# A change to a kernel

A Trainium2 kernel in Tile for eight cores. Each change is traced through the code before it is run; then its result is given, and at the end why.

## The inputs

From the reference program:

~~~python
D_MODEL = 2048
BATCH = 1
SEQ = 256
DEPTH = 1
GRID_W = 64
NA_HEAD_DIM = 64
NA_WIDTH = D_MODEL // 2
NA_HEADS = NA_WIDTH // NA_HEAD_DIM
NA_WIN_ROWS = 8
NA_WIN_COLS = 16
HG_KEY_DIM = 128
HG_VAL_DIM = 128
HG_WIDTH = D_MODEL // 2
HG_HEADS = HG_WIDTH // HG_VAL_DIM
HG_KEY_WIDTH = HG_HEADS * HG_KEY_DIM
HG_CHUNK = 64
N_BRANCHES = 2
NORM_EPS = 1e-6
IN_COLS = 4 * NA_WIDTH + 3 * HG_KEY_WIDTH + 2 * HG_WIDTH + N_BRANCHES * D_MODEL
kernel_name = "hybrid_natten_hgrn2_gated_merge_encoder"
_drawn_inputs = setup_float32
def setup_float32(seed: int = 0) -> dict:
    key = jax.random.key(0)
    ks = jax.random.split(key, 11)
    f32 = jnp.float32
    nrm = lambda k, s: jax.random.normal(k, s, f32)
    x = nrm(ks[0], (BATCH, SEQ, D_MODEL))
    norm_pre_w = 1.0 + 0.02 * nrm(ks[1], (DEPTH, D_MODEL))
    w_in = nrm(ks[2], (DEPTH, D_MODEL, IN_COLS)) * D_MODEL ** -0.5
    b_gate = 0.02 * nrm(ks[3], (DEPTH, N_BRANCHES * D_MODEL))
    na_rel_bias = 0.1 * nrm(ks[4], (DEPTH, NA_HEADS, 2 * NA_WIN_ROWS - 1, 2 * NA_WIN_COLS - 1))
    hg_lb_logits = 0.5 * nrm(ks[5], (DEPTH + 1, 2, HG_KEY_WIDTH))
    hg_norm_w = 1.0 + 0.02 * nrm(ks[6], (DEPTH, HG_WIDTH))
    w_branch = nrm(ks[7], (DEPTH, NA_WIDTH + HG_WIDTH, D_MODEL)) * NA_WIDTH ** -0.5
    w_out = nrm(ks[8], (DEPTH, D_MODEL, D_MODEL)) * D_MODEL ** -0.5
    norm_post_w = 1.0 + 0.02 * nrm(ks[9], (DEPTH, D_MODEL))
    return {"x": x, "norm_pre_w": norm_pre_w, "w_in": w_in, "b_gate": b_gate,
            "na_rel_bias": na_rel_bias, "hg_lb_logits": hg_lb_logits, "hg_norm_w": hg_norm_w,
            "w_branch": w_branch, "w_out": w_out, "norm_post_w": norm_post_w}
def setup_float32(seed=0):
    import zlib
    import numpy as np
    out = dict(_drawn_inputs(seed))
    spreads = {}
    factors = {'b_gate': 8.0, 'na_rel_bias': 12.269, 'hg_norm_w': 11.446, 'norm_post_w': 11.275}
    for name, (base, spread) in spreads.items():
        noise = np.random.default_rng([zlib.crc32(name.encode()), seed]).standard_normal(out[name].shape)
        drawn = base * np.exp(spread * noise) if base else spread * noise
        out[name] = __import__('jax').numpy.asarray(drawn.astype(out[name].dtype))
    for name, factor in factors.items():
        out[name] = (out[name] * factor).astype(out[name].dtype)
    return out
def setup_inputs():
    return {k: jnp.asarray(v).astype(jnp.bfloat16) for k, v in setup_float32(0).items()}
~~~

## The kernel

This version passes the check below.

~~~python
from contextlib import ExitStack
import concourse.bass as bass
import concourse.tile as tile
from concourse import mybir
BF = mybir.dt.bfloat16
F32 = mybir.dt.float32
I8 = mybir.dt.int8
ACT = mybir.ActivationFunctionType
ALU = mybir.AluOpType
AX = mybir.AxisListType
GROUP = [list(range(8))]
ALL8 = ("core_a", "core_b", "hbm")
T = 256
D = 2048
KC = 16
EPS = 1e-6
CLAMP = -40.0
def input_shard_spec():
    return {
        "na_rel_bias": (None, ALL8, None, None),
        "hg_lb_logits": (None, None, ALL8),
        "hg_norm_w": (None, ALL8),
        "w_branch": (None, None, ALL8),
        "w_out": (None, None, ALL8),
        "norm_post_w": (None, ALL8),
    }
def kernel(tc, ins, outs):
    nc = tc.nc
    V, S, G, PE, SP = nc.vector, nc.scalar, nc.gpsimd, nc.tensor, nc.sync
    x, w_in = ins["x"], ins["w_in"]
    out = outs[0]
    PSUM = bass.MemoryType.PSUM
    with tc.tile_pool(name="sb", bufs=1) as sb, tc.tile_pool(name="wk", bufs=2) as wk, tc.tile_pool(
        name="ps", bufs=4, space=PSUM
    ) as ps, ExitStack() as sched:
        ptx = ExitStack()
        ptp = ptx.enter_context(tc.tile_pool(name="pt", bufs=1, space=PSUM))
        def bank(dt=F32):
            return ps.tile([128, 512 if dt == F32 else 1024], dt, name="bank", tag="bank")
        def gbank():
            return pgp.tile([128, 512], F32, name="gbank", tag="gbank")
        def lbank():
            return plp.tile([128, 512], F32, name="lbank", tag="lbank")
        sched.enter_context(tc.manual_schedule())
        epst = sb.tile([128, 1], F32, name="epst")
        G.memset(epst[:], EPS)
        one1 = sb.tile([128, 1], F32, name="one1")
        G.memset(one1[:], 1.0)
        def rsqrt(dst, src, scale):
            S.activation(out=dst, in_=src, func=ACT.Ln, scale=scale, bias=epst[:, 0:1])
            S.activation(out=dst, in_=dst, func=ACT.Exp, scale=-0.5)
        zz = sb.tile([128, 512], BF, name="zz")
        V.memset(zz[:], 0.0)
        S.preload_act_table_set("natural_log_exp_and_others")
        xs = [sb.tile([128, D], BF, name=f"xs{tt}") for tt in range(2)]
        for tt in range(2):
            SP.dma_start(out=xs[tt][:], in_=x[0, tt * 128 : (tt + 1) * 128, :])
        pid = SP.partition_id()
        vpid = V.partition_id()
        vec = sb.tile([KC + 5, 128], BF, name="vec")
        S.dma_start(out=vec[0:KC, :], in_=ins["norm_pre_w"][0, :].rearrange("(k p) -> k p", p=128))
        S.dma_start(out=vec[KC : KC + 4, :], in_=ins["hg_lb_logits"][:, :, :].rearrange("l d p -> (l d) p"))
        S.dma_start(out=vec[KC + 4 : KC + 5, :], in_=ins["hg_norm_w"][:, :])
        def split(name, n):
            return [sb.tile([128, KC // 2, n], BF, name=f"{name}{h}") for h in range(2)]
        def of(t):
            return lambda k: t[k // 8][:, k % 8, :]
        def load_cols(t, base, parts=(0, 1)):
            n = t[0].shape[2]
            for h in parts:
                SP.dma_start(
                    out=t[h][:],
                    in_=w_in[0, h * 1024 : (h + 1) * 1024, bass.ds(pid * n + base, n)].rearrange("(k p) c -> p k c", p=128),
                )
        def load_full(t, src, order=(0, 1)):
            for h in order:
                SP.dma_start(out=t[h][:], in_=src[0, h * 1024 : (h + 1) * 1024, :].rearrange("(k p) c -> p k c", p=128))
        def hold(*tiles):
            for t in tiles:
                G.memset(t[:, 0, 0:1], 0.0)
        def load_sec(w, base):
            for j in range(4):
                SP.dma_start(
                    out=w[j][:],
                    in_=w_in[0, bass.ds((pid % 2) * 1024, 1024), bass.ds((pid // 2) * 1024 + (base + j * 256), 256)].rearrange("(k p) c -> p k c", p=128),
                )
        (t_hz,) = (split(n, 128) for n in ("w_hz",))
        w_hg = [sb.tile([128, 8, 256], BF, name=f"w_hg{j}") for j in range(4)]
        w_na = [sb.tile([128, 8, 256], BF, name=f"w_na{j}") for j in range(4)]
        t_ga, t_gb = w_hg[0:2], w_hg[2:4]
        t_wb, t_wo = (split(n, 256) for n in ("wb", "wo"))
        w_hz, w_ga, w_gb, wb, wo = (of(t) for t in (t_hz, t_ga, t_gb, t_wb, t_wo))
        load_sec(w_hg, 4096)
        load_sec(w_na, 0)
        ident = sb.tile([128, 128], BF, name="ident")
        G.memset(ident[:], 1.0)
        G.affine_select(out=ident[:], in_=ident[:], pattern=[[-1, 128]], compare_op=ALU.is_equal, fill=0.0, base=0, channel_multiplier=1)
        scs = sb.tile([128, 8], F32, name="scs")
        G.memset(scs[:], 1.0)
        G.memset(scs[:, 0:2], 0.125)
        scl = sb.tile([128, 1], F32, name="scl")
        V.tensor_copy(scl[:], scs[:, bass.ds(vpid, 1)])
        oEa = [sb.tile([128, 8, 128], BF, name=f"oEa{tt}") for tt in range(2)]
        oEb = sb.tile([128, 8, T], BF, name="oEb")
        yE = [[sb.tile([128, 8, 128], BF, name=f"yE{tt}{c}") for c in range(2)] for tt in range(2)]
        zE = [[sb.tile([128, 8, 128], BF, name=f"zE{tt}{n}") for n in range(2)] for tt in range(2)]
        sE = [sb.tile([128, 8, 2], BF, name=f"sE{tt}") for tt in range(2)]
        ra = sb.tile([128, 8, T], BF, name="ra")
        rah = sb.tile([128, 8, T], BF, name="rah")
        bufs = oEa + [oEb] + yE[0] + yE[1] + zE[0] + zE[1] + sE + [ra, rah]
        cc = sched.enter_context(tc.collective(replica_groups=GROUP, shared_outs=[t[:] for t in bufs], sems=len(bufs)))
        used = []
        def gather(dst, src, **pat):
            sem = cc.sems[len(used)]
            used.append(sem)
            inc = cc.remote_dma_broadcast_einops(dst, src, remote_sem=sem, **(pat or {"repeat": "R p f -> S p R f"}))
            cc.wait_inc(sem, inc, acquire=[dst])
        ones = sb.tile([128, 128], BF, name="ones")
        G.memset(ones[:], 1.0)
        onef = sb.tile([128, 128], F32, name="onef")
        G.memset(onef[:], 1.0)
        z16 = sb.tile([128, 2, 2, T], BF, name="z16")
        G.memset(z16[:], 0.0)
        lf1 = sb.tile([128, 2, 32], F32, name="lf1")
        lf2 = sb.tile([128, 2, 32], F32, name="lf2")
        G.memset(lf1[:], 0.0)
        G.memset(lf2[:], 0.0)
        qz = sb.tile([128, 2, T], BF, name="qz")
        G.memset(qz[:], 0.0)
        mf = sb.tile([128, 2, 2, 16], I8, name="mf")
        mb = sb.tile([128, 2, 2, 16], I8, name="mb")
        for m_, sgn in ((mf, 1), (mb, -1)):
            G.memset(m_[:], 1)
            for b in range(4):
                blk = m_[32 * b : 32 * b + 32, :, :, :]
                G.affine_select(out=blk, in_=blk, pattern=[[0, 2], [16 * sgn, 2], [sgn, 16]], compare_op=ALU.is_ge, fill=0.0, base=0, channel_multiplier=-sgn)
                if sgn == 1:
                    G.affine_select(out=blk, in_=blk, pattern=[[0, 2], [-16, 2], [0, 16]], compare_op=ALU.is_ge, fill=0.0, base=0, channel_multiplier=1)
                else:
                    G.affine_select(out=blk, in_=blk, pattern=[[0, 2], [16, 2], [0, 16]], compare_op=ALU.is_ge, fill=0.0, base=15, channel_multiplier=-1)
        flip = sb.tile([128, 128], BF, name="flip")
        G.memset(flip[:], 0.0)
        for p0 in (0, 64):
            G.memset(flip[p0 : p0 + 64, p0 : p0 + 64], 1.0)
            G.affine_select(out=flip[p0 : p0 + 64, p0 : p0 + 64], in_=flip[p0 : p0 + 64, p0 : p0 + 64], pattern=[[1, 64]], compare_op=ALU.is_equal, fill=0.0, base=-63, channel_multiplier=1)
        mk = sb.tile([128, 6, 64], BF, name="mk")
        G.memset(mk[:], 0.0)
        for p0 in (0, 64):
            lo, hi = mk[p0 : p0 + 64, :, 0:48], mk[p0 : p0 + 64, :, 16:64]
            G.affine_select(out=lo, in_=lo, pattern=[[0, 6], [1, 48]], compare_op=ALU.is_ge, fill=-1e30, base=-55, channel_multiplier=1)
            G.affine_select(out=hi, in_=hi, pattern=[[0, 6], [-1, 48]], compare_op=ALU.is_ge, fill=-1e30, base=54, channel_multiplier=-1)
        xT = sb.tile([128, KC, T], BF, name="xT")
        ss = sb.tile([128, 2, 4], F32, name="ss")
        rs = sb.tile([128, 2], F32, name="rs")
        vecf = sb.tile([128, KC + 5], F32, name="vecf")
        npwf = vecf
        pwm = bank()
        for _ in range(6):
            PE.matmul(pwm[:], lhsT=zz[:, 0:128], rhs=zz[:], start=True, stop=True)
        V.memset(ss[:], 0.0)
        junk = [sb.tile([128, D], BF, name=f"junk{tt}") for tt in range(2)]
        def sumsq(tt, j, c0, c1, c2):
            S.activation(out=junk[tt][:, c0:c1], in_=xs[tt][:, c0:c1], func=ACT.Square, accum_out=ss[:, tt, j : j + 1])
            V.scalar_tensor_tensor(out=junk[tt][:, c1:c2], in0=xs[tt][:, c1:c2], scalar=1.0, in1=xs[tt][:, c1:c2], op0=ALU.mult, op1=ALU.mult, accum_out=ss[:, tt, j + 1 : j + 2])
        pnw = bank(BF)
        sumsq(0, 0, 0, 1024, D)
        sumsq(1, 0, 0, 640, 1152)
        pts = [ptp.tile([128, 4, T], BF, name=f"pt{b}") for b in range(4)]
        def xpose(tt, b):
            for kk in range(4):
                k = b * 4 + kk
                PE.transpose(pts[b][:, kk, tt * 128 : tt * 128 + 128], xs[tt][:, k * 128 : (k + 1) * 128], ident[:])
        def xevac_v(b):
            V.tensor_tensor(out=xT[:, b * 4 : b * 4 + 4, :], in0=pts[b][:], in1=vecf[:, b * 4 : b * 4 + 4].unsqueeze(2).to_broadcast([128, 4, T]), op=ALU.mult)
        def xevac_s(b):
            for kk in range(4):
                k = b * 4 + kk
                S.activation(out=xT[:, k, :], in_=pts[b][:, kk, :], func=ACT.Copy, scale=vecf[:, k : k + 1])
        xTh = sb.tile([128, 8, T], BF, name="xTh")
        def xhalf(b):
            V.tensor_copy(xTh[:, b * 4 : b * 4 + 4, :], xT[:, bass.ds((vpid % 2) * 8 + b * 4, 4), :])
        for b in (0, 2, 1, 3):
            xpose(0, b)
        PE.transpose(pnw[:, 0 : KC + 5], vec[:], ident[0 : KC + 5, 0 : KC + 5])
        V.tensor_copy(vecf[:], pnw[:, 0 : KC + 5])
        for b in (0, 2, 1, 3):
            xpose(1, b)
        dl = sb.tile([128, 2, 2], F32, name="dl")
        xevac_v(0)
        xevac_s(2)
        xhalf(0)
        xevac_v(1)
        xevac_s(3)
        xhalf(1)
        sumsq(1, 2, 1152, 1600, D)
        V.tensor_reduce(out=rs[:], in_=ss[:], axis=AX.X, op=ALU.add)
        rsqrt(rs[:], rs[:], 1.0 / D)
        dg = sb.tile([128, 2, 128], F32, name="dg")
        V.tensor_tensor(out=dl[:, 0, :], in0=vecf[:, KC + 2 : KC + 4], in1=vecf[:, KC : KC + 2], op=ALU.subtract)
        V.tensor_tensor(out=dl[:, 1, :], in0=vecf[:, KC : KC + 2], in1=vecf[:, KC + 2 : KC + 4], op=ALU.subtract)
        S.activation(out=dg[:, 0, :], in_=ident[:], func=ACT.Copy, scale=rs[:, 0:1])
        V.tensor_scalar(out=dg[:, 1, :], in0=ident[:], scalar1=rs[:, 1:2], scalar2=None, op0=ALU.mult)
        S.activation(out=dl[:], in_=dl[:], func=ACT.Exp)
        lb2 = sb.tile([128, 2, 2], F32, name="lb2")
        V.tensor_scalar(out=lb2[:], in0=dl[:], scalar1=1.0, scalar2=None, op0=ALU.add)
        V.reciprocal(out=lb2[:], in_=lb2[:])
        lnol = sb.tile([128, 2], F32, name="lnol")
        S.activation(out=lnol[:], in_=lb2[:, 1, :], func=ACT.Ln)
        rrow = sb.tile([128, T], F32, name="rrow")
        def times_rrow(dst, src, n):
            V.tensor_tensor(out=dst, in0=src, in1=bass.AP(tensor=rrow[:].tensor, offset=rrow[:].offset, ap=[list(rrow[:].ap[0]), [0, n], [1, T]]), op=ALU.mult)
        def rrow_mm():
            pr = bank()
            for tt in range(2):
                PE.matmul(pr[:, tt * 128 : tt * 128 + 128], lhsT=onef[:], rhs=dg[:, tt, :], start=True, stop=True)
            S.copy(rrow[:], pr[:, 0:T])
        def projT(dst, w, k0=0, k1=KC):
            for k in range(k0, k1):
                PE.matmul(dst, lhsT=w(k), rhs=xT[:, k, :], start=(k == 0), stop=(k == KC - 1))
        def sec_mm(w, j, rhs, p, ks):
            for k, dd in [(k, dd) for k in ks for dd in range(2)] if ks else [(k, dd) for dd in range(2) for k in range(8)]:
                first, last = (k == ks[0], k == ks[-1]) if ks else (k == 0, k == 7)
                PE.matmul(p[dd], lhsT=w[j][:, k, dd * 128 : dd * 128 + 128], rhs=rhs[:, k, :], start=first, stop=last)
        def two(split=False):
            p = bank()
            return [p[:, 0:T], bank()[:, 0:T] if split else p[:, T : 2 * T]]
        ph = sb.tile([128, 8, T], BF, name="ph")
        xTn = sb.tile([128, 8, T], BF, name="xTn")
        ptx.close()
        plp = sched.enter_context(tc.tile_pool(name="pl", bufs=2, space=PSUM))
        pgp = sched.enter_context(tc.tile_pool(name="pg", bufs=2, space=PSUM))
        for j in range(4):
            p = two(j == 0)
            sec_mm(w_hg, j, xTh, p, list(range(8)) if j == 0 else None)
            if j == 0:
                rrow_mm()
            for dd in range(2):
                times_rrow(ph[:, 2 * j + dd : 2 * j + dd + 1, :], p[dd].unsqueeze(1), 1)
            if j in (0, 1):
                times_rrow(xTn[:, 4 * j : 4 * j + 4, :], xTh[:, 4 * j : 4 * j + 4, :], 4)
        gather(rah[:], ph[:], rearrange="R p s f -> s p R f")
        hold(t_ga[0])
        load_cols(t_ga, 9216)
        NBW = 5 * 31 + 64
        nbx = sb.tile([128, 2, NBW], BF, name="nbx")
        nb = sb.tile([128, 2, 6, 64], BF, name="nb")
        for r in range(2):
            SP.dma_start(
                out=nbx[r * 64 : r * 64 + 64, :, :],
                in_=bass.AP(tensor=ins["na_rel_bias"], offset=(5 - r) * 31 - 48, ap=[[1, 64], [465, 2], [1, NBW]]),
            )
        bg = sb.tile([4, 128], BF, name="bg")
        for b in range(2):
            SP.dma_start(out=bg[2 * b : 2 * b + 2, :], in_=ins["b_gate"][0, bass.ds(pid * 256 + 2048 * b, 256)].rearrange("(c p) -> c p", p=128))
        load_cols(t_gb, 9216 + 2048, (0,))
        qk = sb.tile([128, 3, T], F32, name="qk")
        ZW = 264
        Z = sb.tile([128, 2, ZW], F32, name="Z")
        V.memset(Z[:, :, 0:1], 0.0)
        zt = Z[:]
        fst = [None, None]
        rahs = rah[:].rearrange("p (s m) t -> p s m t", m=2)
        def forget_a(d):
            fl = wk.tile([128, T], F32, name="fl")
            fst[d] = fl
            V.tensor_tensor(out=fl[:], in0=rahs[:, 1 + d, 0, :], in1=rahs[:, 1 + d, 1, :], op=ALU.add)
            V.tensor_scalar(out=fl[:], in0=fl[:], scalar1=CLAMP, scalar2=None, op0=ALU.max)
        def forget_b(d):
            fl = fst[d]
            e = wk.tile([128, T], F32, name="e")
            S.activation(out=e[:], in_=fl[:], func=ACT.Exp, scale=-1.0)
            l1 = wk.tile([128, T], F32, name="l1")
            S.activation(out=l1[:], in_=e[:], func=ACT.Ln, bias=one1[:, 0:1])
            l2 = wk.tile([128, T], F32, name="l2")
            S.activation(out=l2[:], in_=e[:], func=ACT.Ln, scale=lb2[:, 0, d : d + 1], bias=one1[:, 0:1])
            V.tensor_tensor_scan(out=Z[:, d, 1 : 1 + T], data0=l2[:], data1=l1[:], initial=0.0, op0=ALU.add, op1=ALU.subtract)
            G.tensor_tensor(out=fl[:], in0=fl[:], in1=l1[:], op=ALU.add)
            S.activation(out=qk[:, 2 * d, :], in_=fl[:], func=ACT.Exp, scale=-1.0, bias=lnol[:, d : d + 1])
        def zap(off, dims):
            return bass.AP(tensor=zt.tensor, offset=zt.offset + off, ap=[list(zt.ap[0])] + dims)
        def rel(dst, blk, ref):
            n = T // blk
            V.tensor_tensor(
                out=dst.rearrange("p d (n b) -> p d n b", b=blk),
                in0=zap(1, [[ZW - 1, 2], [blk, n], [1, blk]]),
                in1=zap(ref, [[ZW, 2], [blk, n], [0, blk]]),
                op=ALU.subtract)
        lvl, dvs = {}, {}
        def level_a(B):
            dv = sb.tile([128, 2, T], F32, name=f"dv{B}")
            dvs[B] = dv
            rel(dv[:], 2 * B, B)
            dvv = dv[:].rearrange("p d (n h b) -> p (d n) h b", h=2, b=B)
            S.activation(out=dvv[:, :, 0, :], in_=dvv[:, :, 0, :], func=ACT.Exp, scale=-1.0)
            S.activation(out=dvv[:, :, 1, :], in_=dvv[:, :, 1, :], func=ACT.Exp, scale=1.0)
        def level_b(B):
            dv5 = dvs[B][:].rearrange("p d (n h b) -> p d n h b", h=2, b=B)
            q5 = qk[:].rearrange("p d (n h b) -> p d n h b", h=2, b=B)
            if B > 16:
                L = sb.tile([128, 2, T], BF, name=f"L{B}")
                L5 = L[:].rearrange("p d (n h b) -> p d n h b", h=2, b=B)
                V.tensor_tensor(out=L5[:, :, :, 0, :], in0=dv5[:, :, :, 0, :], in1=q5[:, 0:2, :, 0, :], op=ALU.mult)
                G.tensor_tensor(out=L5[:, :, :, 1, :], in0=dv5[:, :, :, 1, :], in1=q5[:, 1:3, :, 1, :], op=ALU.mult)
                lvl[B] = L
            else:
                zv = z16[:].rearrange("p d w (n h b) -> p d w n h b", h=2, b=16)
                for d in range(2):
                    V.tensor_tensor(out=zv[:, d, d, :, 0, :], in0=dv5[:, d, :, 0, :], in1=q5[:, d, :, 0, :], op=ALU.mult)
                    G.tensor_tensor(out=zv[:, d, 1 - d, :, 1, :], in0=dv5[:, d, :, 1, :], in1=q5[:, d + 1, :, 1, :], op=ALU.mult)
        def level_mm(B):
            L = lvl[B]
            for n in range(T // (2 * B)):
                lo, mid, hi = n * 2 * B, n * 2 * B + B, (n + 1) * 2 * B
                for d in range(2):
                    s0, s1 = (lo, mid) if d == 0 else (mid, hi)
                    t0, t1 = (mid, hi) if d == 0 else (lo, mid)
                    PE.matmul(ppv[s0 % 128 : s0 % 128 + B, s0 // 128, t0:t1], lhsT=L[:, d, s0:s1], rhs=L[:, d, t0:t1], start=True, stop=True)
        pa = sb.tile([128, 8, T], BF, name="pa")
        def na_mm(j, engines):
            p = two(j == 3)
            sec_mm(w_na, j, xTn, p, None)
            for dd, e in enumerate(engines):
                if e == "s":
                    S.activation(out=pa[:, 2 * j + dd, :], in_=p[dd], func=ACT.Copy, scale=scl[:, 0:1])
                else:
                    V.tensor_scalar(out=pa[:, 2 * j + dd, :], in0=p[dd], scalar1=scl[:, 0:1], scalar2=None, op0=ALU.mult)
        def turn(dst, r4):
            for kt in range(2):
                for m in range(2):
                    PE.matmul(dst[:, kt * 128 : kt * 128 + 128], lhsT=r4[:, m, kt * 128 : kt * 128 + 128], rhs=ident[:], start=(m == 0), stop=(m == 1))
        gt = sb.tile([128, 2, 2, T], F32, name="gt")
        def gate_mm(pg, c, wg, h):
            for k in range(4 * h, 4 * h + 4):
                PE.matmul(pg[:, 0:T], lhsT=wg(k)[:, c * 128 : c * 128 + 128], rhs=xT[:, k, :], start=(k == 0), stop=(k == KC - 1))
        def gate_pre(b, c, pg):
            V.tensor_tensor(out=gt[:, b, c, :], in0=pg[:, 0:T], in1=rrow[:], op=ALU.mult)
        def gate_tanh(b, c):
            S.activation(out=gt[:, b, c, :], in_=gt[:, b, c, :], func=ACT.Tanh, scale=0.5, bias=bgf[:, 2 * b + c : 2 * b + c + 1])
        na_mm(0, "ss")
        for d in range(2):
            forget_a(d)
        na_mm(1, "vv")
        for d in range(2):
            forget_b(d)
        V.tensor_tensor(out=qk[:, 1, :], in0=rahs[:, 0, 0, :], in1=rahs[:, 0, 1, :], op=ALU.add)
        na_mm(2, "vs")
        level_a(128)
        level_a(64)
        na_mm(3, "sv")
        gather(ra[:], pa[:], rearrange="R p s f -> s p R f")
        hold(t_hz[0])
        load_cols(t_hz, 8192)
        load_cols(t_gb, 9216 + 2048, (1,))
        load_full(t_wb, ins["w_branch"])
        wpost = sb.tile([128, 256], BF, name="wpost")
        SP.dma_start(out=wpost[:], in_=bass.AP(tensor=ins["norm_post_w"], offset=0, ap=[[0, 128], [1, 256]]))
        hv = sb.tile([128, 2, 128], BF, name="hv")
        pv = lbank()
        pp = lbank()
        ppv = pp[:].rearrange("p (a t) -> p a t", t=T)
        turn(pv, rahs[:, 3, :, :])
        level_b(128)
        level_a(32)
        level_b(64)
        level_a(16)
        S.copy(hv[:].rearrange("p k d -> p (k d)"), pv[:, 0:T])
        dm = sb.tile([128, 2, T], F32, name="dm")
        rel(dm[:], 16, 8)
        V.tensor_scalar(out=dm[:], in0=dm[:], scalar1=-80.0, scalar2=80.0, op0=ALU.max, op1=ALU.min)
        ep = sb.tile([128, 2, T], F32, name="ep")
        en = sb.tile([128, 2, T], F32, name="en")
        S.activation(out=ep[:], in_=dm[:], func=ACT.Exp)
        S.activation(out=en[:], in_=dm[:], func=ACT.Exp, scale=-1.0)
        pga = [gbank(), gbank()]
        for c in range(2):
            for h in range(4):
                gate_mm(pga[c], c, w_ga, h)
        for B in (128, 64):
            level_mm(B)
        za = sb.tile([128, T], F32, name="za")
        zb = sb.tile([128, T], F32, name="zb")
        sga = sb.tile([128, T], F32, name="sga")
        sgb = sb.tile([128, T], F32, name="sgb")
        oTb = sb.tile([128, T], BF, name="oTb")
        ras = ra[:].rearrange("p (s m) t -> p s m t", m=2)
        kT = sb.tile([128, T], BF, name="kT")
        def qadd(h):
            hs = slice(h * 64, h * 64 + 64)
            V.tensor_tensor(out=qz[hs, h, :], in0=ras[hs, 0, 0, :], in1=ras[hs, 0, 1, :], op=ALU.add)
        def sigmoid_clamped(dst, z):
            S.activation(out=dst, in_=z, func=ACT.Exp, scale=-1.0)
            S.activation(out=dst, in_=dst, func=ACT.Ln, bias=one1[:, 0:1])
            S.activation(out=dst, in_=dst, func=ACT.Exp, scale=-1.0)
        qadd(0)
        V.tensor_tensor(out=kT[:], in0=ras[:, 1, 0, :], in1=ras[:, 1, 1, :], op=ALU.add)
        qadd(1)
        for h in range(2):
            G.tensor_tensor(
                out=nb[:, h, :, :], in0=bass.AP(tensor=nbx[:].tensor, offset=nbx[:].offset + h * NBW, ap=[list(nbx[:].ap[0]), [31, 6], [1, 64]]),
                in1=mk[:], op=ALU.add)
        level_b(32)
        level_b(16)
        lq = sb.tile([128, 2, T], BF, name="lq")
        lk = sb.tile([128, 2, T], BF, name="lk")
        V.tensor_tensor(out=lq[:, 0, :], in0=ep[:, 0, :], in1=qk[:, 1, :], op=ALU.mult)
        G.tensor_tensor(out=lk[:, 1, :], in0=ep[:, 1, :], in1=qk[:, 2, :], op=ALU.mult)
        V.tensor_tensor(out=lk[:, 0, :], in0=en[:, 0, :], in1=qk[:, 0, :], op=ALU.mult)
        V.tensor_tensor(out=lq[:, 1, :], in0=en[:, 1, :], in1=qk[:, 1, :], op=ALU.mult)
        G.tensor_tensor(out=za[:], in0=ras[:, 3, 0, :], in1=ras[:, 3, 1, :], op=ALU.add)
        G.tensor_scalar(out=za[:], in0=za[:], scalar1=CLAMP, scalar2=None, op0=ALU.max)
        sps, mxs, pes, sms = [], [], [], []
        for qt in range(2):
            sp = bank()
            spv = sp[:].rearrange("p (h t) -> p h t", t=T)
            sps.append(spv)
            for h in range(2):
                PE.matmul(spv[:, h, :], lhsT=qz[:, h, qt * 128 : qt * 128 + 128], rhs=kT[:], start=True, stop=False)
                PE.matmul(spv[:, h, :], lhsT=flip[:], rhs=nb[:, h, 2 - 2 * qt : 6 - 2 * qt, :].rearrange("p j c -> p (j c)"), start=False, stop=True)
            mx = wk.tile([128, 2], F32, name="mx")
            V.tensor_reduce(out=mx[:], in_=spv, axis=AX.X, op=ALU.max, negate=True)
            mxs.append(mx)
            pe = wk.tile([128, 2, T], BF, name="pe")
            sm = wk.tile([128, 2], F32, name="sm")
            pes.append(pe)
            sms.append(sm)
            for h in range(2):
                S.activation(out=pe[:, h, :], in_=spv[:, h, :], func=ACT.Exp, bias=mx[:, h : h + 1], accum_out=sm[:, h : h + 1])
        pw = bank()
        turn(pw, ras[:, 2, :, :])
        av = sb.tile([128, 2, 128], BF, name="av")
        V.tensor_copy(av[:], pw[:, 0:T].rearrange("p (k d) -> p k d", k=2))
        for c in range(2):
            gate_pre(0, c, pga[c])
        sigmoid_clamped(sga[:], za[:])
        pz = bank()
        projT(pz[:, 0:T], w_hz, 0, KC)
        pl = lbank()
        plv = pl[:, 0:128].rearrange("p (v a t) -> p v a t", v=2, a=2)
        level_mm(32)
        for a in range(2):
            for b in range(4):
                c0 = a * 128 + b * 32
                o = slice(b * 32, b * 32 + 32)
                for d in range(2):
                    PE.matmul(ppv[o, a, c0 : c0 + 32], lhsT=z16[:, d, 0, c0 : c0 + 32], rhs=z16[:, d, 1, c0 : c0 + 32], start=(d == 0), stop=(d == 1))
        for a in range(2):
            for b in range(4):
                c0 = a * 128 + b * 32
                o = slice(b * 32, b * 32 + 32)
                for d in range(2):
                    PE.matmul(plv[o, d, a, :], lhsT=lk[:, d, c0 : c0 + 32], rhs=lq[:, d, c0 : c0 + 32], start=True, stop=True)
        PTs = []
        for qt in range(2):
            V.reciprocal(out=sms[qt][:], in_=sms[qt][:])
            dq = wk.tile([128, 2, 128], BF, name="dq")
            for h in range(2):
                V.tensor_scalar(out=dq[:, h, :], in0=ident[:], scalar1=sms[qt][:, h : h + 1], scalar2=None, op0=ALU.mult)
            ptb = bank()
            pq_ = ptb[:].rearrange("p (h a t) -> p h a t", h=2, t=128)
            for h in range(2):
                for kt in range(2):
                    PE.matmul(pq_[:, h, kt, :], lhsT=pes[qt][:, h, kt * 128 : kt * 128 + 128], rhs=dq[:, h, :], start=True, stop=True)
            PTs.append((wk.tile([128, 2, 2, 128], BF, name="PT"), pq_))
        pT = sb.tile([128, 2, T], BF, name="pT")
        S.copy(pT[:, 0, :], ppv[:, 0, :])
        S.copy(pT[:, 1, :], ppv[:, 1, :])
        S.copy(PTs[0][0][:], PTs[0][1])
        S.copy(PTs[1][0][:], PTs[1][1])
        V.tensor_tensor(out=zb[:], in0=pz[:, 0:T], in1=rrow[:], op=ALU.mult)
        V.tensor_scalar(out=zb[:], in0=zb[:], scalar1=CLAMP, scalar2=None, op0=ALU.max)
        V.copy_predicated(lf1[:].rearrange("p a t -> p (a t)"), mf[:].rearrange("p a h t -> p (a h t)"), plv[:, 0, :, :].rearrange("p a t -> p (a t)"))
        V.copy_predicated(lf2[:].rearrange("p a t -> p (a t)"), mb[:].rearrange("p a h t -> p (a h t)"), plv[:, 1, :, :].rearrange("p a t -> p (a t)"))
        V.tensor_tensor(out=lf1[:], in0=lf1[:], in1=lf2[:], op=ALU.add)
        def diag(ap, b):
            return bass.AP(tensor=ap.tensor, offset=ap.offset + b * 32, ap=[list(ap.ap[0]), [T + 128, 2], [1, 32]])
        for b in range(4):
            o = slice(b * 32, b * 32 + 32)
            V.tensor_tensor(out=diag(pT[o, :, :], b), in0=diag(ppv[o, :, :], b), in1=lf1[o, :, :], op=ALU.add)
        G.tensor_tensor(out=za[:], in0=za[:], in1=sga[:], op=ALU.mult)
        pgb = [gbank(), gbank()]
        for h in (0, 1):
            gate_mm(pgb[0], 0, w_gb, h)
        oTa = [sb.tile([128, 128], BF, name=f"oTa{tt}") for tt in range(2)]
        for tt in range(2):
            ts = slice(tt * 128, tt * 128 + 128)
            poa = bank()
            for h in range(2):
                for kt in range(2):
                    PE.matmul(poa[:, h * 128 : (h + 1) * 128], lhsT=av[:, kt, :], rhs=PTs[tt][0][:, h, kt, :], start=(kt == 0), stop=(kt == 1))
            for h in range(2):
                hs = slice(h * 64, h * 64 + 64)
                V.tensor_tensor(out=oTa[tt][hs, :], in0=poa[hs, h * 128 : (h + 1) * 128], in1=za[hs, ts], op=ALU.mult)
            gather(oEa[tt][:], oTa[tt][:])
        hold(t_wo[0])
        load_full(t_wo, ins["w_out"], (0,))
        G.tensor_scalar(out=wpost[:], in0=wpost[:], scalar1=0.5, scalar2=None, op0=ALU.mult)
        po = bank()
        for st in range(2):
            PE.matmul(po[:, 0:T], lhsT=hv[:, st, :], rhs=pT[:, st, :], start=(st == 0), stop=(st == 1))
        osq = sb.tile([128, T], BF, name="osq")
        S.activation(out=osq[:], in_=po[:, 0:T], func=ACT.Square)
        ob = sb.tile([128, T], F32, name="ob")
        V.tensor_copy(ob[:], po[:, 0:T])
        sigmoid_clamped(sgb[:], zb[:])
        for h in (2, 3):
            gate_mm(pgb[0], 0, w_gb, h)
        pn = bank()
        PE.matmul(pn[:, 0:T], lhsT=ones[:], rhs=osq[:], start=True, stop=True)
        rb = sb.tile([128, T], F32, name="rb")
        rsqrt(rb[:], pn[:, 0:T], 1.0 / 128)
        bgf = sb.tile([128, 4], F32, name="bgf")
        pbg = bank(BF)
        PE.transpose(pbg[:, 0:4], bg[:], ident[0:4, 0:4])
        V.tensor_scalar(out=bgf[:], in0=pbg[:, 0:4], scalar1=0.5, scalar2=None, op0=ALU.mult)
        S.preload_act_table_set("exp_and_others")
        V.scalar_tensor_tensor(out=ob[:], in0=ob[:], scalar=vecf[:, KC + 4 : KC + 5], in1=zb[:], op0=ALU.mult, op1=ALU.mult)
        V.tensor_tensor(out=ob[:], in0=ob[:], in1=sgb[:], op=ALU.mult)
        V.tensor_tensor(out=oTb[:], in0=ob[:], in1=rb[:], op=ALU.mult)
        gather(oEb[:], oTb[:])
        hold(t_wo[1])
        load_full(t_wo, ins["w_out"], (1,))
        for h in range(4):
            gate_mm(pgb[1], 1, w_gb, h)
        for c in range(2):
            gate_tanh(0, c)
        for c in range(2):
            gate_pre(1, c, pgb[c])
            gate_tanh(1, c)
        S.preload_act_table_set("natural_log_exp_and_others")
        yT = [[sb.tile([128, 128], BF, name=f"yT{tt}{c}") for c in range(2)] for tt in range(2)]
        py = {}
        def y_mm(tt, c, b):
            if (tt, c) not in py:
                py[tt, c] = bank()[:, 0:256].rearrange("p (b t) -> p b t", b=2)
            ts = slice(tt * 128, tt * 128 + 128)
            for r in range(8):
                PE.matmul(py[tt, c][:, b, :], lhsT=wb(b * 8 + r)[:, c * 128 : c * 128 + 128], rhs=oEb[:, r, ts] if b else oEa[tt][:, r, :], start=(r == 0), stop=(r == 7))
        def y_out(tt, c):
            ts = slice(tt * 128, tt * 128 + 128)
            yg = wk.tile([128, 2, 128], F32, name="yg")
            V.scalar_tensor_tensor(out=yg[:], in0=gt[:, :, c, ts], scalar=1.0, in1=py[tt, c], op0=ALU.add, op1=ALU.mult)
            V.tensor_tensor(out=yT[tt][c][:], in0=yg[:, 0, :], in1=yg[:, 1, :], op=ALU.add)
            gather(yE[tt][c][:], yT[tt][c][:])
        y_mm(0, 0, 0)
        y_mm(0, 1, 0)
        y_mm(1, 0, 0)
        for c in range(2):
            y_mm(0, c, 1)
            y_out(0, c)
        y_mm(1, 1, 0)
        for c in range(2):
            y_mm(1, c, 1)
            y_out(1, c)
        px = [[gbank(), gbank()], [lbank(), lbank()]]
        for tt in range(2):
            for i in range(2):
                PE.matmul(px[tt][i][:], lhsT=ident[:], rhs=xs[tt][:, 1024 + i * 512 : 1536 + i * 512], start=True, stop=False)
        def rstd(tt):
            sst = wk.tile([128, 1], F32, name="sst")
            V.tensor_reduce(out=sst[:], in_=sE[tt][:, :, :], axis=AX.XY, op=ALU.add)
            rsqrt(sst[:], sst[:], 0.25 / D)
            return sst
        sst = [None, None]
        for tt in range(2):
            szb = wk.tile([128, 2], BF, name="szb")
            zm = [wk.tile([128, 128], BF, name=f"zm{n}") for n in range(2)]
            for n in range(2):
                pzz = bank()
                for c in range(2):
                    for r in range(8):
                        PE.matmul(pzz[:, 0:128], lhsT=yE[tt][c][:, r, :], rhs=wo(2 * r + c)[:, n * 128 : n * 128 + 128], start=(c == 0 and r == 0), stop=(c == 1 and r == 7))
                junk2 = wk.tile([128, 128], BF, name="junk2")
                if n == 0:
                    V.tensor_tensor(out=zm[n][:], in0=pzz[:, 0:128], in1=wpost[:, n * 128 : n * 128 + 128], op=ALU.mult)
                    gather(zE[tt][0][:], zm[0][:])
                with nc.allow_low_precision(reason="each of the 16 partial sums is rounded once"):
                    S.activation(out=junk2[:], in_=pzz[:, 0:128], func=ACT.Square, accum_out=szb[:, n : n + 1])
                if n == 1:
                    gather(sE[tt][:], szb[:])
                    V.tensor_tensor(out=zm[n][:], in0=pzz[:, 0:128], in1=wpost[:, n * 128 : n * 128 + 128], op=ALU.mult)
                    gather(zE[tt][1][:], zm[1][:])
        sst[0] = rstd(0)
        def put(tt, v, c0):
            SP.dma_start(out=out[0, tt * 128 : (tt + 1) * 128, c0 : c0 + 512], in_=v)
        for tt in range(2):
            f = sb.tile([128, 8, 256], BF, name=f"f{tt}")
            dz = wk.tile([128, 128], BF, name="dz")
            S.activation(out=dz[:], in_=ident[:], func=ACT.Copy, scale=sst[tt][:, 0:1])
            for n in range(2):
                cs = slice(n * 128, n * 128 + 128)
                V.tensor_scalar(out=f[:, 0:4, cs], in0=zE[tt][n][:, 0:4, :], scalar1=sst[tt][:, 0:1], scalar2=None, op0=ALU.mult)
            for i in range(2):
                r = 4 + 2 * i
                pxv = px[tt][i][:].rearrange("p (r n c) -> p r n c", r=2, n=2)
                for n in range(2):
                    PE.matmul(pxv[:, :, n, :], lhsT=dz[:], rhs=zE[tt][n][:, r : r + 2, :], start=False, stop=(n == 1))
            def fv(i):
                return f[:, 2 * i : 2 * i + 2, :].rearrange("p r c -> p (r c)")
            def addx(E, i):
                E.tensor_tensor(out=fv(i), in0=fv(i), in1=xs[tt][:, i * 512 : i * 512 + 512], op=ALU.add)
            if tt == 0:
                addx(V, 0)
                put(tt, fv(0), 0)
                addx(G, 1)
                sst[1] = rstd(1)
                V.tensor_copy(fv(2), px[tt][0][:])
                put(tt, fv(2), 1024)
                put(tt, fv(1), 512)
                late = (fv(3), px[tt][1])
            else:
                S.copy(late[0], late[1][:])
                put(0, late[0], 1536)
                for i in range(2):
                    addx(V, i)
                    put(tt, fv(i), 512 * i)
                    if i == 0:
                        S.copy(fv(2), px[tt][0][:])
                        put(tt, fv(2), 1024)
                S.copy(f[:, 6, :], px[tt][1][:, 0:256])
                V.tensor_copy(f[:, 7, :], px[tt][1][:, 256:512])
                put(tt, fv(3), 1536)
~~~

## The check

Each version is built for the chip and then run in the instruction-level simulator with its race detector on. The run must end, and the outputs must be finite and agree with the reference within bounds. A version can fail by a data race, a semaphore race, a deadlock, NaN or inf, wrong values, a read of memory that it has not written, or a refusal by the build. The simulator fills memory that was never written with NaN and refuses most reads of bytes that still belong to an earlier tile. Tile gives a tile its slot at its first write; tiles of one tag take their slots in the order in which the code first writes them, while other ready work may be reordered; a deadlock over slots is found when the kernel is built.

## Change 1, to the kernel above

~~~diff
--- before.py
+++ after.py
@@ -30,13 +30,17 @@
     x, w_in = ins["x"], ins["w_in"]
     out = outs[0]
     PSUM = bass.MemoryType.PSUM
+    PSUM = bass.MemoryType.PSUM
     with tc.tile_pool(name="sb", bufs=1) as sb, tc.tile_pool(name="wk", bufs=2) as wk, tc.tile_pool(
-        name="ps", bufs=4, space=PSUM
-    ) as ps, ExitStack() as sched:
+        name="ps", bufs=2, space=PSUM
+    ) as ps, tc.tile_pool(name="pg", bufs=2, space=PSUM) as pgp, ExitStack() as sched:
         ptx = ExitStack()
         ptp = ptx.enter_context(tc.tile_pool(name="pt", bufs=1, space=PSUM))
+        pools, turns = [ps], [0]
         def bank(dt=F32):
-            return ps.tile([128, 512 if dt == F32 else 1024], dt, name="bank", tag="bank")
+            p = pools[turns[0] // 2 % len(pools)]
+            turns[0] += 1
+            return p.tile([128, 512 if dt == F32 else 1024], dt, name="bank", tag="bank")
         def gbank():
             return pgp.tile([128, 512], F32, name="gbank", tag="gbank")
         def lbank():
@@ -87,9 +91,10 @@
         (t_hz,) = (split(n, 128) for n in ("w_hz",))
         w_hg = [sb.tile([128, 8, 256], BF, name=f"w_hg{j}") for j in range(4)]
         w_na = [sb.tile([128, 8, 256], BF, name=f"w_na{j}") for j in range(4)]
-        t_ga, t_gb = w_hg[0:2], w_hg[2:4]
-        t_wb, t_wo = (split(n, 256) for n in ("wb", "wo"))
+        t_gb = w_hg[0:2]
+        t_ga, t_wb, t_wo = (split(n, 256) for n in ("w_ga", "wb", "wo"))
         w_hz, w_ga, w_gb, wb, wo = (of(t) for t in (t_hz, t_ga, t_gb, t_wb, t_wo))
+        load_cols(t_ga, 9216, (0,))
         load_sec(w_hg, 4096)
         load_sec(w_na, 0)
         ident = sb.tile([128, 128], BF, name="ident")
@@ -158,10 +163,12 @@
         for _ in range(6):
             PE.matmul(pwm[:], lhsT=zz[:, 0:128], rhs=zz[:], start=True, stop=True)
         V.memset(ss[:], 0.0)
-        junk = [sb.tile([128, D], BF, name=f"junk{tt}") for tt in range(2)]
+        junk = [sb.tile([128, 1024], BF, name=f"junk{e}") for e in range(2)]
         def sumsq(tt, j, c0, c1, c2):
-            S.activation(out=junk[tt][:, c0:c1], in_=xs[tt][:, c0:c1], func=ACT.Square, accum_out=ss[:, tt, j : j + 1])
-            V.scalar_tensor_tensor(out=junk[tt][:, c1:c2], in0=xs[tt][:, c1:c2], scalar=1.0, in1=xs[tt][:, c1:c2], op0=ALU.mult, op1=ALU.mult, accum_out=ss[:, tt, j + 1 : j + 2])
+            if c1 > c0:
+                S.activation(out=junk[0][:, 0 : c1 - c0], in_=xs[tt][:, c0:c1], func=ACT.Square, accum_out=ss[:, tt, j : j + 1])
+            if c2 > c1:
+                V.scalar_tensor_tensor(out=junk[1][:, 0 : c2 - c1], in0=xs[tt][:, c1:c2], scalar=1.0, in1=xs[tt][:, c1:c2], op0=ALU.mult, op1=ALU.mult, accum_out=ss[:, tt, j + 1 : j + 2])
         pnw = bank(BF)
         sumsq(0, 0, 0, 1024, D)
         sumsq(1, 0, 0, 640, 1152)
@@ -192,7 +199,7 @@
         xevac_v(1)
         xevac_s(3)
         xhalf(1)
-        sumsq(1, 2, 1152, 1600, D)
+        sumsq(1, 2, 1152, D, D)
         V.tensor_reduce(out=rs[:], in_=ss[:], axis=AX.X, op=ALU.add)
         rsqrt(rs[:], rs[:], 1.0 / D)
         dg = sb.tile([128, 2, 128], F32, name="dg")
@@ -207,8 +214,8 @@
         lnol = sb.tile([128, 2], F32, name="lnol")
         S.activation(out=lnol[:], in_=lb2[:, 1, :], func=ACT.Ln)
         rrow = sb.tile([128, T], F32, name="rrow")
-        def times_rrow(dst, src, n):
-            V.tensor_tensor(out=dst, in0=src, in1=bass.AP(tensor=rrow[:].tensor, offset=rrow[:].offset, ap=[list(rrow[:].ap[0]), [0, n], [1, T]]), op=ALU.mult)
+        def times_rrow(dst, src, n, E=V):
+            E.tensor_tensor(out=dst, in0=src, in1=bass.AP(tensor=rrow[:].tensor, offset=rrow[:].offset, ap=[list(rrow[:].ap[0]), [0, n], [1, T]]), op=ALU.mult)
         def rrow_mm():
             pr = bank()
             for tt in range(2):
@@ -217,30 +224,45 @@
         def projT(dst, w, k0=0, k1=KC):
             for k in range(k0, k1):
                 PE.matmul(dst, lhsT=w(k), rhs=xT[:, k, :], start=(k == 0), stop=(k == KC - 1))
-        def sec_mm(w, j, rhs, p, ks):
+        def sec_mm(w, j, rhs, p, ks=None):
             for k, dd in [(k, dd) for k in ks for dd in range(2)] if ks else [(k, dd) for dd in range(2) for k in range(8)]:
-                first, last = (k == ks[0], k == ks[-1]) if ks else (k == 0, k == 7)
-                PE.matmul(p[dd], lhsT=w[j][:, k, dd * 128 : dd * 128 + 128], rhs=rhs[:, k, :], start=first, stop=last)
+                PE.matmul(p[dd], lhsT=w[j][:, k, dd * 128 : dd * 128 + 128], rhs=rhs[:, k, :], start=(k == 0), stop=(k == 7))
         def two(split=False):
             p = bank()
             return [p[:, 0:T], bank()[:, 0:T] if split else p[:, T : 2 * T]]
         ph = sb.tile([128, 8, T], BF, name="ph")
         xTn = sb.tile([128, 8, T], BF, name="xTn")
+        gt = sb.tile([128, 2, 2, T], F32, name="gt")
+        def gate_mm(pg, c, wg, h):
+            for k in range(4 * h, 4 * h + 4):
+                PE.matmul(pg[:, 0:T], lhsT=wg(k)[:, c * 128 : c * 128 + 128], rhs=xT[:, k, :], start=(k == 0), stop=(k == KC - 1))
+        def gate_pre(b, c, pg):
+            V.tensor_tensor(out=gt[:, b, c, :], in0=pg[:, 0:T], in1=rrow[:], op=ALU.mult)
+        def gate_tanh(b, c):
+            S.activation(out=gt[:, b, c, :], in_=gt[:, b, c, :], func=ACT.Tanh, scale=0.5, bias=bgf[:, 2 * b + c : 2 * b + c + 1])
+        pga = [gbank(), gbank()]
+        p0 = two(True)
+        for q in range(2):
+            for c in range(2):
+                gate_mm(pga[c], c, w_ga, q)
+            sec_mm(w_hg, 0, xTh, p0, range(4 * q, 4 * q + 4))
         ptx.close()
+        pools.append(sched.enter_context(tc.tile_pool(name="pm", bufs=2, space=PSUM)))
+        turns[0] = 2
         plp = sched.enter_context(tc.tile_pool(name="pl", bufs=2, space=PSUM))
-        pgp = sched.enter_context(tc.tile_pool(name="pg", bufs=2, space=PSUM))
+        rrow_mm()
         for j in range(4):
-            p = two(j == 0)
-            sec_mm(w_hg, j, xTh, p, list(range(8)) if j == 0 else None)
-            if j == 0:
-                rrow_mm()
+            p = two() if j else p0
+            if j:
+                sec_mm(w_hg, j, xTh, p)
             for dd in range(2):
                 times_rrow(ph[:, 2 * j + dd : 2 * j + dd + 1, :], p[dd].unsqueeze(1), 1)
-            if j in (0, 1):
-                times_rrow(xTn[:, 4 * j : 4 * j + 4, :], xTh[:, 4 * j : 4 * j + 4, :], 4)
+            if j == 0:
+                times_rrow(xTn[:, 0:4, :], xTh[:, 0:4, :], 4)
+                times_rrow(xTn[:, 4:8, :], xTh[:, 4:8, :], 4, G)
         gather(rah[:], ph[:], rearrange="R p s f -> s p R f")
-        hold(t_ga[0])
-        load_cols(t_ga, 9216)
+        hold(t_ga[1])
+        load_cols(t_ga, 9216, (1,))
         NBW = 5 * 31 + 64
         nbx = sb.tile([128, 2, NBW], BF, name="nbx")
         nb = sb.tile([128, 2, 6, 64], BF, name="nb")
@@ -252,6 +274,7 @@
         bg = sb.tile([4, 128], BF, name="bg")
         for b in range(2):
             SP.dma_start(out=bg[2 * b : 2 * b + 2, :], in_=ins["b_gate"][0, bass.ds(pid * 256 + 2048 * b, 256)].rearrange("(c p) -> c p", p=128))
+        load_cols(t_hz, 8192)
         load_cols(t_gb, 9216 + 2048, (0,))
         qk = sb.tile([128, 3, T], F32, name="qk")
         ZW = 264
@@ -265,17 +288,18 @@
             fst[d] = fl
             V.tensor_tensor(out=fl[:], in0=rahs[:, 1 + d, 0, :], in1=rahs[:, 1 + d, 1, :], op=ALU.add)
             V.tensor_scalar(out=fl[:], in0=fl[:], scalar1=CLAMP, scalar2=None, op0=ALU.max)
-        def forget_b(d):
-            fl = fst[d]
-            e = wk.tile([128, T], F32, name="e")
-            S.activation(out=e[:], in_=fl[:], func=ACT.Exp, scale=-1.0)
-            l1 = wk.tile([128, T], F32, name="l1")
-            S.activation(out=l1[:], in_=e[:], func=ACT.Ln, bias=one1[:, 0:1])
-            l2 = wk.tile([128, T], F32, name="l2")
-            S.activation(out=l2[:], in_=e[:], func=ACT.Ln, scale=lb2[:, 0, d : d + 1], bias=one1[:, 0:1])
-            V.tensor_tensor_scan(out=Z[:, d, 1 : 1 + T], data0=l2[:], data1=l1[:], initial=0.0, op0=ALU.add, op1=ALU.subtract)
-            G.tensor_tensor(out=fl[:], in0=fl[:], in1=l1[:], op=ALU.add)
-            S.activation(out=qk[:, 2 * d, :], in_=fl[:], func=ACT.Exp, scale=-1.0, bias=lnol[:, d : d + 1])
+        def forget_b():
+            es = [[wk.tile([128, T], F32, name=f"e{i}") for i in range(3)] for d in range(2)]
+            for d in range(2):
+                S.activation(out=es[d][0][:], in_=fst[d][:], func=ACT.Exp, scale=-1.0)
+            for d in range(2):
+                e, l1, l2 = es[d]
+                S.activation(out=l1[:], in_=e[:], func=ACT.Ln, bias=one1[:, 0:1])
+                S.activation(out=l2[:], in_=e[:], func=ACT.Ln, scale=lb2[:, 0, d : d + 1], bias=one1[:, 0:1])
+                V.tensor_tensor_scan(out=Z[:, d, 1 : 1 + T], data0=l2[:], data1=l1[:], initial=0.0, op0=ALU.add, op1=ALU.subtract)
+                G.tensor_tensor(out=fst[d][:], in0=fst[d][:], in1=l1[:], op=ALU.add)
+            for d in range(2):
+                S.activation(out=qk[:, 2 * d, :], in_=fst[d][:], func=ACT.Exp, scale=-1.0, bias=lnol[:, d : d + 1])
         def zap(off, dims):
             return bass.AP(tensor=zt.tensor, offset=zt.offset + off, ap=[list(zt.ap[0])] + dims)
         def rel(dst, blk, ref):
@@ -287,10 +311,14 @@
                 op=ALU.subtract)
         lvl, dvs = {}, {}
         def level_a(B):
+            level_rel(B)
+            level_exp(B)
+        def level_rel(B):
             dv = sb.tile([128, 2, T], F32, name=f"dv{B}")
             dvs[B] = dv
             rel(dv[:], 2 * B, B)
-            dvv = dv[:].rearrange("p d (n h b) -> p (d n) h b", h=2, b=B)
+        def level_exp(B):
+            dvv = dvs[B][:].rearrange("p d (n h b) -> p (d n) h b", h=2, b=B)
             S.activation(out=dvv[:, :, 0, :], in_=dvv[:, :, 0, :], func=ACT.Exp, scale=-1.0)
             S.activation(out=dvv[:, :, 1, :], in_=dvv[:, :, 1, :], func=ACT.Exp, scale=1.0)
         def level_b(B):
@@ -318,7 +346,7 @@
         pa = sb.tile([128, 8, T], BF, name="pa")
         def na_mm(j, engines):
             p = two(j == 3)
-            sec_mm(w_na, j, xTn, p, None)
+            sec_mm(w_na, j, xTn, p)
             for dd, e in enumerate(engines):
                 if e == "s":
                     S.activation(out=pa[:, 2 * j + dd, :], in_=p[dd], func=ACT.Copy, scale=scl[:, 0:1])
@@ -328,28 +356,20 @@
             for kt in range(2):
                 for m in range(2):
                     PE.matmul(dst[:, kt * 128 : kt * 128 + 128], lhsT=r4[:, m, kt * 128 : kt * 128 + 128], rhs=ident[:], start=(m == 0), stop=(m == 1))
-        gt = sb.tile([128, 2, 2, T], F32, name="gt")
-        def gate_mm(pg, c, wg, h):
-            for k in range(4 * h, 4 * h + 4):
-                PE.matmul(pg[:, 0:T], lhsT=wg(k)[:, c * 128 : c * 128 + 128], rhs=xT[:, k, :], start=(k == 0), stop=(k == KC - 1))
-        def gate_pre(b, c, pg):
-            V.tensor_tensor(out=gt[:, b, c, :], in0=pg[:, 0:T], in1=rrow[:], op=ALU.mult)
-        def gate_tanh(b, c):
-            S.activation(out=gt[:, b, c, :], in_=gt[:, b, c, :], func=ACT.Tanh, scale=0.5, bias=bgf[:, 2 * b + c : 2 * b + c + 1])
         na_mm(0, "ss")
         for d in range(2):
             forget_a(d)
+        V.tensor_tensor(out=qk[:, 1, :], in0=rahs[:, 0, 0, :], in1=rahs[:, 0, 1, :], op=ALU.add)
         na_mm(1, "vv")
-        for d in range(2):
-            forget_b(d)
-        V.tensor_tensor(out=qk[:, 1, :], in0=rahs[:, 0, 0, :], in1=rahs[:, 0, 1, :], op=ALU.add)
+        forget_b()
         na_mm(2, "vs")
-        level_a(128)
-        level_a(64)
+        level_rel(128)
+        level_rel(64)
         na_mm(3, "sv")
+        level_exp(128)
+        level_exp(64)
         gather(ra[:], pa[:], rearrange="R p s f -> s p R f")
-        hold(t_hz[0])
-        load_cols(t_hz, 8192)
+        hold(t_gb[1])
         load_cols(t_gb, 9216 + 2048, (1,))
         load_full(t_wb, ins["w_branch"])
         wpost = sb.tile([128, 256], BF, name="wpost")
@@ -358,12 +378,10 @@
         pv = lbank()
         pp = lbank()
         ppv = pp[:].rearrange("p (a t) -> p a t", t=T)
-        turn(pv, rahs[:, 3, :, :])
         level_b(128)
         level_a(32)
         level_b(64)
         level_a(16)
-        S.copy(hv[:].rearrange("p k d -> p (k d)"), pv[:, 0:T])
         dm = sb.tile([128, 2, T], F32, name="dm")
         rel(dm[:], 16, 8)
         V.tensor_scalar(out=dm[:], in0=dm[:], scalar1=-80.0, scalar2=80.0, op0=ALU.max, op1=ALU.min)
@@ -371,10 +389,13 @@
         en = sb.tile([128, 2, T], F32, name="en")
         S.activation(out=ep[:], in_=dm[:], func=ACT.Exp)
         S.activation(out=en[:], in_=dm[:], func=ACT.Exp, scale=-1.0)
-        pga = [gbank(), gbank()]
         for c in range(2):
-            for h in range(4):
+            for h in (2, 3):
                 gate_mm(pga[c], c, w_ga, h)
+        turn(pv, rahs[:, 3, :, :])
+        S.copy(hv[:].rearrange("p k d -> p (k d)"), pv[:, 0:T])
+        pz = bank()
+        projT(pz[:, 0:T], w_hz, 0, KC)
         for B in (128, 64):
             level_mm(B)
         za = sb.tile([128, T], F32, name="za")
@@ -394,6 +415,8 @@
         qadd(0)
         V.tensor_tensor(out=kT[:], in0=ras[:, 1, 0, :], in1=ras[:, 1, 1, :], op=ALU.add)
         qadd(1)
+        for c in range(2):
+            gate_pre(0, c, pga[c])
         for h in range(2):
             G.tensor_tensor(
                 out=nb[:, h, :, :], in0=bass.AP(tensor=nbx[:].tensor, offset=nbx[:].offset + h * NBW, ap=[list(nbx[:].ap[0]), [31, 6], [1, 64]]),
@@ -429,11 +452,10 @@
         turn(pw, ras[:, 2, :, :])
         av = sb.tile([128, 2, 128], BF, name="av")
         V.tensor_copy(av[:], pw[:, 0:T].rearrange("p (k d) -> p k d", k=2))
-        for c in range(2):
-            gate_pre(0, c, pga[c])
         sigmoid_clamped(sga[:], za[:])
-        pz = bank()
-        projT(pz[:, 0:T], w_hz, 0, KC)
+        pgb = [gbank(), gbank()]
+        for h in (0, 1):
+            gate_mm(pgb[0], 0, w_gb, h)
         pl = lbank()
         plv = pl[:, 0:128].rearrange("p (v a t) -> p v a t", v=2, a=2)
         level_mm(32)
@@ -477,9 +499,6 @@
             o = slice(b * 32, b * 32 + 32)
             V.tensor_tensor(out=diag(pT[o, :, :], b), in0=diag(ppv[o, :, :], b), in1=lf1[o, :, :], op=ALU.add)
         G.tensor_tensor(out=za[:], in0=za[:], in1=sga[:], op=ALU.mult)
-        pgb = [gbank(), gbank()]
-        for h in (0, 1):
-            gate_mm(pgb[0], 0, w_gb, h)
         oTa = [sb.tile([128, 128], BF, name=f"oTa{tt}") for tt in range(2)]
         for tt in range(2):
             ts = slice(tt * 128, tt * 128 + 128)
~~~

### Trace

1. The diff, in order.
 - PSUM is assigned twice. `ps` shrinks from 4 to 2 buffers, and `pg` opens early with 2.
 - `bank()` now picks from `pools` in pairs, by `turns[0] // 2 % len(pools)`.
 - `t_gb` is now `w_hg[0:2]`. `t_ga` gets its own tiles `w_ga0`/`w_ga1`, and half 0 is loaded first.
 - `junk` becomes two 1024-wide tiles. `sumsq` skips empty ranges, and the last call becomes `(1, 2, 1152, D, D)`.
 - `times_rrow` takes an engine. `sec_mm` has new start/stop flags.
 - The gate helpers and `gt` move up. Gate quarters 0 and 1 interleave with section 0 in `p0`.
 - `pm` opens after `ptx.close()`, and `turns[0] = 2`.
 - Half of `xTn` is computed on G. The holds and loads of `t_ga`, `t_hz` and `t_gb` move.
 - `forget_b` handles both directions, with tags e0..e2. `level_a` is split. `qk[:, 1]` moves.
 - `turn(pv)`, `pz`, `gate_pre(0, ...)` and `pgb` move.

2. PSUM totals. `pts` has four names of 4*256*2 = 2048 bytes, one bank each. Before the close: ps 2 + pg 2 + pt 4 = 8 banks. After it: ps 2 + pg 2 + pm 2 + pl 2 = 8. The Trainium skill's PSUM page gives 8 banks of 2 KiB per partition, so it fits exactly. Every access to `pts` (xpose, xevac) is emitted before `ptx.close()`.

3. Does the `bank()` rotation ask for a slot whose holder is released later in the code? By hand:
 - Before the close, all in ps: pwm, pnw, then both `p0` banks. pwm ends with its matmuls, and pnw ends with `V.tensor_copy(vecf[:], ...)`. Both come before the first `p0` write.
 - Turn 2 is pr and turn 3 is section j=1, both in pm. Turns 4 and 5 are j=2 and j=3 in ps, after `times_rrow` has read both `p0` banks.
 - Turns 6 and 7 are na0 and na1 in pm. Turns 8 and 9 are na2 and the first bank of na3 in ps. Turn 10 is the second bank of na3, in pm.
 - Turn 11 is `pz` in pm, held until the `zb` multiply.
 - Turns 12 and 13 are the two `sp` banks in ps. Turn 14 is `pw` and turn 15 is ptb of qt=0, both in pm.
 - Turns 16 and 17 are ptb of qt=1 and poa 0 in ps. Turns 18 and 19 are poa 1 and po in pm.
 - Turns 20 and 21 are pn and pbg in ps.
 - Turns 22 and 23 are py00 and py01 in pm. Turns 24 and 25 are py10 and py11 in ps. Turns 26 to 29 are the four pzz, pm then ps.

4. The tight spot is turn 15. `pz` holds one pm bank, and `zb` is emitted after ptb's matmuls. The other pm bank is `pw`'s, released by `V.tensor_copy(av[:], ...)`, which is emitted before the PTs loop. Slots come from a free pool, so ptb takes `pw`'s bank. If slots instead rotated strictly, ptb would land on `pz`. PE would then wait for V's `zb`, which stands behind the `dq` operations and needs only `pz` and `rrow`. No engine cycle follows from that either, although a strictly code-ordered build could object. The risk is small and not excluded with certainty.

5. The rest of the rotation. Turn 16 needs an `sp` bank, last read by the S exps of the softmax, emitted earlier. Turn 18 needs `pz` or ptb 0; both are read by `zb` and `S.copy(PTs[0][0][:], ...)` before it. Turns 22 and 23 follow the last reads of poa 1 and po. py10 is written before `y_out(0, c)`; py10 and py11 take the two ps banks freed by pn, read by `rsqrt`, and pbg, in whichever order. Each is released earlier in the code.

6. gbank and lbank. `pga` takes both pg banks. `gate_pre(0, c, pga[c])` reads them after `qadd(1)`, and `pgb[0]` is first written after that, following `sigmoid_clamped(sga[:], za[:])`. `px[0]` follows `gate_pre(1, ...)`. For pl, `turn(pv)` is written before `level_mm(128)` writes pp, matching the tile order, and `pl` follows `S.copy(hv...)`. These close.

7. Can interleaved groups clear each other's written-bits? The first q trip issues pga[0] k=0..3, pga[1] k=0..3, then `p0` k=0..3 with dd alternating. The second does k=4..7. There are four tiles in four banks: two gbanks and the two of `two(True)`. start is `k == 0` only. The PSUM page says a start clears its own bank × quadrants, so no other group is touched. Gate k=8..15 comes later with start false, into pga banks nothing else has written; stop falls at k=15. `range(0, 4)` is truthy, so the interleaved list is taken. With ks=None, dd=0 runs to k=7 before dd=1 starts in the shared bank, as the flags require.

8. Who writes what the early gate matmuls read? k=0..7 reads `w_ga0`, filled by `load_cols(t_ga, 9216, (0,))`. xT chunks 0..7 come from `xevac_v(0)` and `xevac_v(1)`. Columns are pid*256 + 9216, at most 11264 against 13312. `w_ga1` is filled after `hold(t_ga[1])`, before `for h in (2, 3)`. `w_gb` k=0..7 is `w_hg0`, reloaded after section 0's reads; k=8..15 is `w_hg1`, held and reloaded after section 1's. Each overwrite is a tracked dependency. `t_hz` is loaded before projT and its tiles have no earlier reader, so the dropped hold protects no data.

9. `sumsq` ranges. For tt=0: 0-1024 and 1024-2048. For tt=1: 0-640, 640-1152 and 1152-2048. The widest is 1024, equal to the tile, and the last is 896. ss[:, 1, 3] is unwritten by `sumsq` but zeroed by `V.memset(ss[:], 0.0)`. The sums are complete. junk0 belongs to S and junk1 to V.

10. The G multiply. `times_rrow(xTn[:, 4:8, :], xTh[:, 4:8, :], 4, G)` reads a bf16 SBUF tile and the f32 SBUF tile `rrow` with a stride-0 middle dim. There is no PSUM operand, which is the bar the GPSIMD page sets; the Trainium skill does not say bf16 and f32 inputs may not mix. `rrow` is written by `S.copy` in `rrow_mm()` before the loop. na_mm reads xTn afterwards.

11. forget_b and levels. es holds two tiles each of e0, e1 and e2 with bufs=2, so both directions live at once. fst is written by forget_a before. Per direction the order Exp, two Ln, scan, G add, Exp is kept. `qk[:, 1]` is a separate slice. `level_rel` follows the scan, `level_exp` follows it on S, and `level_b` comes after. Act functions stay Exp/Ln, and the first tanh comes after `S.preload_act_table_set("exp_and_others")`.

12. SBUF space. The change is +8192 for w_ga, -4096 for junk, 0 for e0..e2 against e/l1/l2: +4096. Passing total: before `junk` 109792 (weights, xs, shared buffers, masks, xT); junk 8192 gives 117984; through xTn 132416; through Z 140288; dv, L, pa, gt 159744; through `yT` 179744; f (bf16) 187936; wk 17664 gives 205600. New total 209696, against 208 KiB = 212992. It fits with 3296 bytes left, though that limit is stated as approximate.

13. Semaphores. The gathers keep their count and order (rah, ra, oEa, ...), so each takes the same `cc.sems` index. `hold` is an ordinary memset followed by a load of the same tile.

14. Engine cycles. PE waits for ga half 1, which waits for SP and G's hold; G's gather of ph needs only the sections, which precede on PE. S's hv copy waits for `turn(pv)`, behind those gates. V's gate_pre waits for PE work that needs no later V result. No loop forms.

15. No fault was found. The riskiest new access is ptb of qt=0 in pm while `pz` is still held; `V.tensor_copy(av[:], ...)` frees the other bank before it. Next come the gate groups left open across phases, closed by each having its own bank. The forecast is a pass.

Verdict before the run: it passes the check (chance of passing: 84 in 100).

### Result

The version passed the check.

## Why change 1 passed

A near version deadlocked:

~~~text
concourse.bass_interp.DeadlockException: Deadlock detected!
Tile bank_366 (needed by I-367, InstMatmult from kernel.py::222) is waiting for a slot of tag 'bank' (without tag= or offset=, a tile's tag is its name) of pool 'ps' (bufs=2); all of that tag's slots are held by bank_325, bank_326.
If the tiles on a line above must be live at the same time, raise bufs= for their tag or give some of them another tag.
Core 0, ins I-368, InstMatmult from kernel.py::222 deadlocked waiting for instruction I-367, InstMatmult from kernel.py::222 to start in instruction I-368
[cut]
~~~

From that version to this one:

~~~diff
--- before.py
+++ after.py
@@ -249,4 +249,5 @@
         ptx.close()
         pools.append(sched.enter_context(tc.tile_pool(name="pm", bufs=2, space=PSUM)))
+        turns[0] = 2
         plp = sched.enter_context(tc.tile_pool(name="pl", bufs=2, space=PSUM))
         rrow_mm()
@@ -382,5 +383,4 @@
         level_b(64)
         level_a(16)
-        S.copy(hv[:].rearrange("p k d -> p (k d)"), pv[:, 0:T])
         dm = sb.tile([128, 2, T], F32, name="dm")
         rel(dm[:], 16, 8)
@@ -394,4 +394,5 @@
                 gate_mm(pga[c], c, w_ga, h)
         turn(pv, rahs[:, 3, :, :])
+        S.copy(hv[:].rearrange("p k d -> p (k d)"), pv[:, 0:T])
         pz = bank()
         projT(pz[:, 0:T], w_hz, 0, KC)
~~~

The tightest place is `rrow_mm()`. Both `p0` banks are still held there: they are freed only when `times_rrow` has read them, and that reads `rrow`. `S.copy(rrow[:], pr[:, 0:T])` writes `rrow` from `pr`, so `pr` needs a bank while both `p0` banks are live.

Before the close, pwm, pnw and the two `p0` banks use turns 0 to 3, all in `ps`, which now has two slots. `turns[0] = 2` gives `pr` turn 2, and 2 // 2 % 2 = 1 selects `pm`.

The near version lacks that line. Its counter stands at 4, and 4 // 2 % 2 = 0 puts `pr` in `ps`: `pr` waits for `p0`, `p0` for `rrow`, and `rrow` for `pr`. The message fits: a matmul waits for a slot in `ps` (bufs=2), held by bank_325 and bank_326. Counted with the diff's hunk headers, line 222 is `PE.matmul(pr[:, tt * 128 : tt * 128 + 128], ...)` in `rrow_mm()`, so bank_366 is `pr` and I-367 and I-368 are its two matmuls. By then `p0` has taken over the slots of pwm and pnw, so bank_325 and bank_326 are the `p0` pair.

The other moved line is a separate repair. In the near version `S.copy(hv...)` stood before `turn(pv, ...)` and so read `pv` before anything wrote it; the message printed here does not report that, and `pv` is in `pl`, not in `ps`.

In the earlier passing kernel `bufs=4` protected this: `p0` and `pr` took three of four slots.

The deciding rule comes from the message and the code: when all slots of its tag in its pool are held, a tile's first write waits until one is released. By the check's text, such a deadlock is found when the kernel is built.

On a chip. No chip run of this version is shown, and a pass in the simulator leaves that open.

The trace in hindsight. The forecast was right. Step 3 decided it by placing "Turn 2 is pr" in pm, but it never set `pr` against the two live `p0` banks, so the main risk was passed without being named. Step 14 is false in "G's gather of ph needs only the sections": `ph` is written by `times_rrow`, which also needs `rrow`, and so `pr`. Step 15 is false in "The riskiest new access is ptb of qt=0": by step 4's own account no engine cycle follows even there, while `pr` in `ps` closes one. The bank turns and the 209696 bytes recount correctly. The pass settles that ptb and the SBUF total fit at the build. It does not settle step 4's guess about slot policy.

To carry over. When a pool is split and tiles alternate between the parts by a counter, recompute the counter at the switch, and check that a tile whose result is needed to free the held tiles does not land in their pool when it is full.
